# A change to a kernel

A Trainium2 kernel in raw Bass. Each change is traced through the code before it is run; then its result is given, and at the end why.

## The inputs

From the reference program:

~~~python
D_MODEL = 1024
BATCH = 1
SEQ = 256
DEPTH = 2
EPS = 1e-6
GLA_HEADS = 4
GLA_DK = 128
GLA_DV = 256
GLA_GATE_RANK = 16
GLA_GATE_TAU = 16.0
GLA_CHUNK = 64
GLA_PROJ = GLA_HEADS * (2 * GLA_DK + 2 * GLA_DV) + GLA_GATE_RANK
SWA_HEADS = 16
SWA_KV_HEADS = 4
SWA_GROUP = SWA_HEADS // SWA_KV_HEADS
SWA_HEAD_DIM = 64
SWA_WINDOW = 128
SWA_BLOCK = 128
ROT_DIM = SWA_HEAD_DIM // 4
ROPE_THETA = 500000.0
PEER_HEADS = 8
PEER_N_KEYS = 128
PEER_EXPERTS = PEER_N_KEYS * PEER_N_KEYS
PEER_TOPK = 16
PEER_QDIM = 256
PEER_BLOCK = 128
CHUNK = 64
Q_BLOCK = 128
D_FF = 4 * D_MODEL
A_HEADS = 4
A_DQK = 128
A_DV = D_MODEL // A_HEADS
B_HEADS = 8
B_NOPE = 128
B_ROPE = 64
B_VDIM = D_MODEL // B_HEADS
B_QLORA = 384
B_KVLORA = 256
ROPE_THETA_2 = 10000.0
N_A = DEPTH // 2
N_B = DEPTH - N_A
A_PROJ = A_HEADS * (2 * A_DQK + A_DV) + D_MODEL + 2 * A_HEADS
_drawn_inputs = setup_inputs
def setup_inputs(seed=0):
    out = dict(first_inputs(seed))
    for name, value in second_inputs(seed + 1).items():
        if name != "x":
            out[name + "_2"] = value
    return out
def setup_inputs(seed=0):
    import zlib
    import numpy as np
    out = dict(_drawn_inputs(seed))
    spreads = {}
    factors = {'norm_g': 3.314,
     'gla_b_g2': 4.359,
     'gla_norm_g': 7.062,
     'kv_mod_b': 6.407,
     'kv_norm_g': 8.0,
     'swa_sinks': 8.0,
     'mod_b_2': 2.682,
     'norm_g_2': 3.094,
     'a_head_norm_2': 8.0,
     'b_q_norm_2': 8.0,
     'kv_mod_b_2': 8.0,
     'kv_norm_2': 8.0,
     'kv_lora_norm_2': 8.0}
    for name, (base, spread) in spreads.items():
        noise = np.random.default_rng([zlib.crc32(name.encode()), seed]).standard_normal(out[name].shape)
        drawn = base * np.exp(spread * noise) if base else spread * noise
        out[name] = __import__('jax').numpy.asarray(drawn.astype(out[name].dtype))
    for name, factor in factors.items():
        out[name] = (out[name] * factor).astype(out[name].dtype)
    return out
~~~

## The kernel

This version passes the check below. Parts that the changes do not touch are left out, as marked.

~~~python
from contextlib import ExitStack
import numpy as np
import concourse.bass as bass
from concourse import mybir
from concourse.alu_op_type import AluOpType as ALU
ACT = mybir.ActivationFunctionType
AX = mybir.AxisListType.X
F32 = mybir.dt.float32
I32 = mybir.dt.int32
U32 = mybir.dt.uint32
F32R = mybir.dt.float32r
FP16 = mybir.dt.float16
P = 128
D = 1024
DC = D // P
SEQ = 256
NT = SEQ // P
EPS = 1e-6
SLAB = 2048
RING = 2
ROUTE_RING = 4
BANK = 512
# ... lines 23 to 25 left out
CHUNK = 64
SWA_H, SWA_KV, SWA_D = 16, 4, 64
PEER_H, KEYS, TOPK = 8, 128, 16
# ... lines 29 to 42 left out
START = {}
# ... lines 44 to 101 left out
def build(nc, io, marks):
    new_marks = {}
    with ExitStack() as ctx:
# ... lines 105 to 124 left out
        gate = sb("gate", [P, KEYS * SEQ])
        ring = sb("ring", [P, RING, SLAB])
# ... lines 127 to 141 left out
        after = sb("after", [P, 2 * P])
# ... lines 143 to 151 left out
        split_hi = sb("split_hi", [P, 2, D], F32R)
        split_lo = sb("split_lo", [P, 2, D], F32R)
# ... lines 154 to 159 left out
        gate_hi = sb("gate_hi", [P, 2, SEQ], F32R)
        gate_lo = sb("gate_lo", [P, 2, SEQ], F32R)
        c_loop = sb("c_loop", [P, D])[:, :]
        mod_w = sb("mod_w", [P, 2, D])
        class Area:
            def __init__(self, buf, at=0):
                self.buf, self.at = buf, at
            def take(self, *shape):
                n = int(np.prod(shape))
                ap = self.buf[:, self.at:self.at + n]
                self.at += n
# ... lines 171 to 179 left out
        common = Area(gate)
# ... lines 181 to 184 left out
        LAYER = common.at
        assert (LAYER, LAYER - DC * SEQ) == (LAYER_AT, Y_AT)
        fin_row = yT.rearrange("p a b -> p (a b)")[:, 0:D]
        kept = gate[:, LAYER:LAYER + NT * D].rearrange("p (a b) -> p a b", a=NT)
        vector_steps, scalar_steps, tensor_steps, gpsimd_steps = (
            sem("vector_steps"), sem("scalar_steps"), sem("tensor_steps"), sem("gpsimd_steps"))
        slab_landed = [[sem(f"slab_landed{j}_{e}") for e in range(2)] for j in range(RING)]
        slab_used = sem("slab_used")
        hi_made, lo_made = sem("hi_made"), sem("lo_made")
        gate_lo_made = sem("gate_lo_made")
        hi_free, lo_free = sem("hi_free"), sem("lo_free")
        x_kept, x_back = sem("x_kept"), sem("x_back")
        sems = {"V": vector_steps, "A": scalar_steps, "T": tensor_steps, "G": gpsimd_steps, "S": slab_used, "L": lo_free}
# ... lines 198 to 228 left out
            def wait_ge(self, semaphore, value):
                if self.seen.get(id(semaphore), 0) < value:
                    self.seen[id(semaphore)] = value
                    self.eng.wait_ge(semaphore, value)
# ... lines 233 to 241 left out
        G0 = Area(gate, LAYER)
# ... lines 243 to 248 left out
        GLA_AT = G0.at
        shift_mod = Area(gate, GLA_AT).take(DC, D)
        c_row = gate[:, KEYS * SEQ - D:KEYS * SEQ]
        dkv_w = gate[:, DKV_AT:DKV_AT + DKV]
        qb_rope_w = gate[:, QB_ROPE_AT:QB_ROPE_AT + QB_ROPE]
# ... lines 254 to 256 left out
        c2_row = gate[0:1, GLA_AT + DC * D + 2 * D:GLA_AT + DC * D + 3 * D]
# ... lines 258 to 381 left out
        def row_scalar(a, name, bank):
            for n in range(2):
                a.wait_ge(*when(f"{name}.sum{n}"))
                nc.scalar.activation(row[:, n * BANK:(n + 1) * BANK], ps[:, bank + n, :], ACT.Copy) \
# ... lines 386 to 389 left out
        def stats_scalar(a, name, after, src=None, n=D, parts=NT):
# ... lines 391 to 415 left out
        def norm_scalar(a, name, after):
# ... lines 417 to 419 left out
            nc.scalar.activation(xn[:, 1, :], x[:, 1, :], ACT.Copy, scale=stat[:, 49:50]) \
# ... lines 421 to 448 left out
        def first_turned_scalar(a):
            shift = PLACE[MOD1[0] + SH1]
            for c in range(DC):
# ... lines 452 to 456 left out
                if c % 2:
                    a.wait_ge(*when(f"n1.T{c}"))
                    nc.scalar.activation(gla_hi[:, c - 1:c + 1, :].rearrange("p a b -> p (a b)"),
                                         hT[:, c - 1:c + 1, :].rearrange("p a b -> p (a b)"), ACT.Copy) \
# ... lines 461 to 502 left out
        def slab(t, s):
            for e in range(2):
                t.eng.wait_ge(slab_landed[s % RING][e], 16 * (s // RING + 1))
            return ring[:, s % RING, :]
        def gemm_T(t, name, weights, blocks, chunks, src, ready, bank=0, nbanks=4):
            per = min(blocks, 4 if chunks == 3 else SLAB // (chunks * P))
            for b in range(blocks):
                s = START[weights] + b // per
                w = slab(t, s) if b % per == 0 else ring[:, s % RING, :]
# ... lines 512 to 515 left out
                for c in range(chunks):
                    for mark in ready(c):
                        t.wait_ge(*when(mark))
                    at = (b % per) * chunks * P + c * P
                    ins = nc.tensor.matmul(ps[:, bk, (b % 2) * SEQ:(b % 2 + 1) * SEQ], w[:, at:at + P], src[:, c, :],
# ... lines 521 to 527 left out
        def gemm_M(t, name, weights, chunks, per, width, src, ready, bank=0, last_by_tile=False):
# ... lines 529 to 534 left out
            def product(c, nb, i):
                n = min(BANK, width - nb * BANK)
                at = (c % per) * width + nb * BANK
                s = START[weights] + c // per
                return nc.tensor.matmul(ps[:, bank + 2 * nb + i, 0:n], src[:, c, i * P:(i + 1) * P],
                                        ring[:, s % RING, at:at + n], start=(c == 0), stop=(c == chunks - 1))
# ... lines 541 to 579 left out
        def tile_gemm_M(t, name, weights, slabs, hi, lo, hi_mark, lo_mark, banks, width=D, last_by_tile=False):
# ... lines 581 to 585 left out
            kinds = ((split_hi, hi), (split_hi, lo), (split_lo, hi))
            def product(b, w, src, n, nb, i):
                at_ = n * width + nb * BANK
                if b == n == 0 and w is split_hi and src is hi:
                    for mark in read[banks[2 * nb + i]]:
                        t.wait_ge(*when(mark))
                return nc.tensor.matmul(ps[:, banks[2 * nb + i], :], src[:, b * per + n, i * P:(i + 1) * P],
                                        w[:, b % 2, at_:at_ + BANK], start=(b == n == 0 and w is split_hi and src is hi),
                                        stop=True, skip_group_check=True)
            def full(ins, nb, i):
                if (nb, i) == (nbs - 1, NT - 1):
                    new_marks[f"{name}.full{2 * nb + i}"] = ("L", 2 + TILE0[weights] + tiles)
                    ins.then_inc(lo_free, 1)
                else:
                    ins.then_inc(tensor_steps, t.step(f"{name}.full{2 * nb + i}"))
            def ready(b, w, src):
                tile = TILE0[weights] + b
                t.eng.wait_ge(lo_made if w is split_lo else hi_made, tile + 1)
                for n in range(per):
                    t.wait_ge(*when((lo_mark if src is lo else hi_mark)(b * per + n)))
            if last_by_tile:
                for kind in (((split_hi, hi), (split_lo, hi)), ((split_hi, lo),)):
                    for b in range(2):
                        for w, src in kind:
# ... lines 610 to 613 left out
                            if w is split_lo:
                                ins.then_inc(lo_free, 1)
                            elif src is lo:
                                ins.then_inc(hi_free, 1)
            for b in range(2 if last_by_tile else 0, tiles - (2 if last_by_tile else 0)):
                for w, src in kinds:
                    ready(b, w, src)
                    if b == tiles - 1 and w is split_lo:
                        break
                    for n in range(per):
                        for nb in range(nbs):
                            for i in range(NT):
                                if b < tiles - 1 or n < per - 1 or src is hi:
                                    ins = product(b, w, src, n, nb, i)
                                if w is split_lo and n == nb == i == 0:
                                    ins.then_inc(hi_free, 1)
                if b < tiles - 1:
                    ins.then_inc(lo_free, 1)
            if not last_by_tile:
                b, n, end = tiles - 1, per - 1, (nbs - 1, NT - 1)
                places = [(nb, i) for nb in range(nbs) for i in range(NT)]
                for m in range(n):
                    for nb, i in places:
                        product(b, split_lo, hi, m, nb, i)
                for nb, i in places[:-1]:
                    product(b, split_lo, hi, n, nb, i)
                for nb, i in places:
                    ins = product(b, split_hi, lo, n, nb, i)
                    if (nb, i) != end:
                        full(ins, nb, i)
                ins.then_inc(hi_free, 1)
                full(product(b, split_lo, hi, n, *end), *end)
            if last_by_tile:
                for b in (tiles - 2, tiles - 1):
                    for w, src in kinds:
                        ready(b, w, src)
                        for nb in range(nbs):
                            ins = product(b, w, src, 0, nb, 0)
                            if b == tiles - 1 and w is split_lo:
                                full(ins, nb, 0)
                for nb in range(nbs):
                    for b in (tiles - 2, tiles - 1):
                        for w, src in kinds:
                            ins = product(b, w, src, 0, nb, 1)
                            if nb == nbs - 1 and src is lo:
                                ins.then_inc(hi_free, 1)
                        if nb == nbs - 1 and b == tiles - 2:
                            ins.then_inc(lo_free, 1)
                    full(ins, nb, 1)
        def turned_hi_scalar(a, name, dst, bank=0):
            for b in range(DC // 2):
                a.wait_ge(*when(f"{name}.turned{b}"))
                nc.scalar.activation(dst[:, 2 * b:2 * b + 2, :].rearrange("p a b -> p (a b)"), ps[:, bank + b, :], ACT.Copy) \
# ... lines 667 to 696 left out
        def stat_col(s, kind, i, nb=0):
# ... lines 698 to 724 left out
        def tile_norm_scalar(a, name, x_name, between=None):
            tile_squares_scalar(a, name, 1, x_name, between)
            a.wait_ge(*when(f"{name}.rstd1"))
            nc.scalar.activation(xn[:, 1, half(1)], x[:, 1, half(1)], ACT.Copy, scale=stat_col(1, "rstd", 1)) \
# ... lines 729 to 745 left out
        def added_vector(v, name, i, nb, returned=0, rstd=None):
# ... lines 747 to 898 left out
        S1 = Area(gate, GLA_AT)
# ... lines 900 to 911 left out
        assert S1.at == GLA_LO_AT
        o_ = S1.take(NT, D)
        assert S1.at <= KEYS * SEQ
# ... lines 915 to 1000 left out
        def gla_scalar(a):
            a.wait_ge(*when("gl.full"))
            nc.scalar.activation(glT[0:16, :], ps[0:16, 4, 0:SEQ], ACT.Copy).then_inc(scalar_steps, a.step("glT"))
            splits_scalar(a, "gla_qk", 0, 2)
            def out(g):
                a.wait_ge(*when(f"gla_qk.full{g}"))
                dst = (q if g < 2 else k)[:, 2 * (g % 2):2 * (g % 2) + 2, :].rearrange("p a b -> p (a b)")
                nc.scalar.activation(dst, ps[:, g, :], ACT.Copy).then_inc(scalar_steps, a.step(f"gla_qk.out{g}"))
# ... lines 1009 to 1034 left out
            for g in range(4):
                a.wait_ge(*when(f"gla_v.full{g}"))
                nc.scalar.activation(v_[:, g % 2, (g // 2) * BANK:(g // 2 + 1) * BANK], ps[:, g, :], ACT.Copy) \
                    .then_inc(scalar_steps, a.step(f"gla_v.out{g}"))
            for i in range(NT):
                a.wait_ge(*when(f"gla.kd_turned{i}"))
                nc.scalar.activation(kd[:, i, :, :].rearrange("p a b -> p (a b)"), ps[:, 4 + i, :], ACT.Copy) \
# ... lines 1042 to 1049 left out
            for i in range(NT):
                for g in range(2):
# ... lines 1052 to 1057 left out
                    nc.scalar.activation(o_[:, i, g * BANK:(g + 1) * BANK], ps[:, bk, :], ACT.Copy) \
# ... lines 1059 to 1062 left out
        def gla_vector(v):
# ... lines 1064 to 1147 left out
            for n in range(NCH - 1):
                bk = 4 + 2 * (n % 2)
                v.wait_ge(*when(f"gla.kv{n}"))
                for h in range(H_GLA):
# ... lines 1152 to 1154 left out
                    else:
                        at = (n + 1) * CHUNK - 1
                        ins = nc.vector.scalar_tensor_tensor(out=state[:, n, h, :], in0=state[:, n - 1, h, :],
                                                             scalar=e_pos[:, h, at:at + 1], in1=src,
# ... lines 1159 to 1182 left out
        scores = gate[:, SCORES:].rearrange("p (t g n) -> p t g n", t=NT, g=2 * PEER_H)
        peer_qT = gate[:, 80 * SEQ:(80 + 2 * PEER_H) * SEQ].rearrange("p (g n) -> p g n", g=2 * PEER_H)
# ... lines 1185 to 1189 left out
        B = Area(small, A.at)
# ... lines 1191 to 1200 left out
        assert A.at <= 4224
# ... lines 1202 to 1214 left out
        assert A.at <= 4224
# ... lines 1216 to 1221 left out
        assert B.at <= 4224
        def split_gemm_T(t, name, weights, blocks, hi, lo, nbanks=4, source=None):
            for b in range(blocks):
# ... lines 1225 to 1230 left out
                t.eng.wait_ge(hi_made, tile + 1)
                tile = TILE0[weights] + b
                def passes(w, part, src, chunks=range(DC)):
                    for c in chunks:
                        t.wait_ge(*when(f"{source or name}.{part}{c}"))
                        ins = nc.tensor.matmul(out, w[:, b % 2, c * P:(c + 1) * P], src[:, c, :],
                                               start=(c == 0 and w is split_hi and src is hi),
                                               stop=(c == DC - 1 and w is split_lo))
                        if b and c == 0 and w is split_lo:
                            ins.then_inc(hi_free, 1)
                    return ins
                passes(split_hi, "hi", hi)
                if b:
                    passes(split_hi, "lo", lo)
                t.eng.wait_ge(lo_made, tile + 1)
                if b:
                    passes(split_lo, "hi", hi).then_inc(lo_free, 1)
                else:
                    passes(split_lo, "hi", hi, range(DC - 1))
                    passes(split_hi, "lo", lo).then_inc(hi_free, 1)
                    passes(split_lo, "hi", hi, range(DC - 1, DC)).then_inc(lo_free, 1)
                if b % 2:
                    new_marks[f"{name}.full{b // 2}"] = ("L", 2 + tile + 1)
                    free[bk] = [f"{name}.out{b // 2}"]
        def peer_score_tensor(t, l):
            split_gemm_T(t, f"pq{l}", f"peer_q{l}", 2 * PEER_H, hT_hi, hT_lo)
            for i in range(NT):
                for g in range(2 * PEER_H):
                    bk = 4 + (4 * i + g // 4) % 4
                    if g % 4 == 0:
                        for mark in free[bk]:
                            t.wait_ge(*when(mark))
                        t.wait_ge(*when(f"pq{l}.out{min(7, 2 * (g // 4) + 1)}"))
                    ins = nc.tensor.matmul(ps[:, bk, (g % 4) * KEYS:(g % 4 + 1) * KEYS], peer_qT[:, g, i * P:(i + 1) * P],
                                           subk[:, l, g % 2, :], start=True, stop=True)
                    if g % 4 == 3:
                        ins.then_inc(tensor_steps, t.step(f"sc{l}.full{i}{g // 4}"))
                        free[bk] = [f"sc{l}.out{i}{g // 4}"]
            for b in range(4):
                for mark in free[b]:
                    t.wait_ge(*when(mark))
            first_tile = TILE0[f"u{l}"]
            def u_slab(i, j):
                t.eng.wait_ge(u_drained, i * 8 + (l * 68 + j + 1))
                for e in range(2):
                    tile = first_tile + 2 * j + e
                    out = ps[:, j % 4, e * SEQ:(e + 1) * SEQ]
                    t.eng.wait_ge(hi_made, i * 16 + (tile + 1))
                    for part in (hT_hi, hT_lo):
                        for c in range(DC):
                            nc.tensor.matmul(out, split_hi[:, e, c * P:(c + 1) * P], part[:, c, :],
                                             start=(part is hT_hi and c == 0), stop=False)
                    t.eng.wait_ge(lo_made, i * 16 + (tile + 1))
                    for c in range(DC):
                        ins = nc.tensor.matmul(out, split_lo[:, e, c * P:(c + 1) * P], hT_hi[:, c, :],
                                               start=False, stop=(c == DC - 1))
                        if c == 0:
                            ins.then_inc(hi_free, 1)
                    ins.then_inc(lo_free, 1)
            with t.eng.Fori(0, PAIRED_FROM // 8) as i:
                for j in range(8):
                    u_slab(i, j)
            def paired_tile(i, j, e):
                tile = first_tile + 2 * j + e
                bank = (2 * j + e) % 4
                t.eng.wait_ge(hi_made, i * 16 + (tile + 1))
                for c in range(DC):
                    nc.tensor.matmul(ps[:, bank, :].rearrange("p (a n) -> p a n", a=2), split_hi[:, e, c * P:(c + 1) * P],
                                     h_parts[:, :, c, :], start=(c == 0), stop=False, skip_group_check=True)
                t.eng.wait_ge(lo_made, i * 16 + (tile + 1))
                for c in range(DC):
                    ins = nc.tensor.matmul(ps[:, bank, SEQ:2 * SEQ], split_lo[:, e, c * P:(c + 1) * P], hT_hi[:, c, :],
                                           start=False, stop=(c == DC - 1), skip_group_check=True)
                    if c == 0:
                        ins.then_inc(hi_free, 1)
                ins.then_inc(lo_free, 1)
            t.eng.wait_ge(u_drained, l * 68 + PAIRED_FROM + 2)
            for slab in range(PAIRED_FROM, 64):
                if slab == TURN_AT:
                    peer_turn_tensor(t, l)
                if slab >= ROUTES_FROM:
                    routes_group_tensor(t, 2 * l * GROUPS + slab - ROUTES_FROM)
                t.eng.wait_ge(u_added, l * PAIRED + slab - PAIRED_FROM + 1)
                if slab == PAIRED_FROM + 1:
                    t.eng.wait_ge(u_drained, l * 68 + PAIRED_FROM + 4)
                for e in range(2):
                    paired_tile(slab // 8, slab % 8, e)
            t.seen.clear()
        def split_hi_scalar(a, name, i, j, e, per=4):
# ... lines 1320 to 1331 stand in the diff
                    tile = TILE0[name] + 2 * j + e
                    g.wait_ge(lo_made, tile)
                    g.wait_ge(hi_made, tile + 1)
                    g.wait_ge(lo_free, tile + 1)
                    nc.gpsimd.tensor_tensor(split_lo[:, e, :], ring[:, (START[name] + j) % RING, e * D:(e + 1) * D],
                                            split_hi[:, e, :].bitcast(F32), ALU.subtract).then_inc(lo_made, 1)
        def routes_gpsimd(g, l):
            g.eng.wait_ge(routes_cleared[l], 16 * CLEARS)
            routes = io["routes"][l].rearrange("a p t -> (a p t)").unsqueeze(1)
            for b in range(BATCHES):
                g.wait_ge(*when(f"weights{l}.{b}"))
                for hh in range(PER):
                    g.wait_ge(routes_added, 16 * TOPK * ((l * BATCHES + b) * PER + hh))
                    for k in range(TOPK):
                        n = hh * TOPK + k
                        g.eng.indirect_dma_start(
                            out=routes,
                            out_offset=bass.IndirectOffsetOnAxis(ap=r_index[:, b, n:n + 1].bitcast(U32), axis=0),
                            in_=r_weight[:, b, n:n + 1], in_offset=None, compute_op=ALU.add) \
                            .then_inc(routes_added, 16)
            g.wait_ge(routes_added, 16 * HK * (l + 1))
            g.wait_ge(*when(f"sel{l}.turned"))
            for slab in range(ROUTE_RING):
                g.eng.dma_start(route_in[slab], routes_of(l, slab)).then_inc(first_routes_landed, 16)
        def routes_of(l, slab):
            return io["routes"][l][2 * slab:2 * slab + 2].rearrange("a p t -> p a t")
        def route_load_scalar(a, l, slab):
            a.eng.dma_start(route_in[slab % ROUTE_RING], routes_of(l, slab)).then_inc(route_landed[slab % ROUTE_RING], 16)
        def split_lo_vector(v, name, i, j, e):
            tile = TILE0[name] + 2 * j + e
            v.eng.wait_ge(hi_made, i * 16 + (tile + 1))
            v.eng.wait_ge(lo_free, i * 16 + (tile + 1))
            if name in ("v0", "v1"):
                nc.vector.tensor_tensor(gate_lo[:, e, :], at(gate, i, 16 * SEQ, (2 * j + e) * SEQ, SEQ),
                                        gate_hi[:, e, :].bitcast(F32), ALU.subtract).then_inc(gate_lo_made, 1)
            nc.vector.tensor_tensor(split_lo[:, e, :], ring[:, (START[name] + j) % RING, e * D:(e + 1) * D],
                                    split_hi[:, e, :].bitcast(F32), ALU.subtract).then_inc(lo_made, 1)
        def peer_score_scalar(a, l):
            tile_norm_scalar(a, f"n2_{l}", ("gla_out", "swa_out")[l],
                             lambda: split_hi_scalar(a, f"peer_q{l}", 0, 0, 0))
            a.wait_ge(x_kept, 64 * (l + 1))
            for c in range(DC):
                chunk_scalar(a, f"n2_{l}", hT_hi, c, 4, scale_c, MOD1[l] + SH2, f"pq{l}.hi{c}")
            split_hi_scalar(a, f"peer_q{l}", 0, 0, 1)
            for g in range(8):
                for e in range(2):
                    if g < 7:
                        split_hi_scalar(a, f"peer_q{l}", 0, g + 1, e)
                a.wait_ge(*when(f"pq{l}.full{g}"))
                nc.scalar.activation(peer_qT[:, 2 * g:2 * g + 2, :].rearrange("p a b -> p (a b)"),
                                     ps[:, g % 4, :], ACT.Copy).then_inc(scalar_steps, a.step(f"pq{l}.out{g}"))
            for j in range(4):
                nc.scalar.activation(stat[:, 60 + j:61 + j], zeros[:, 0:1], ACT.Copy).then_inc(u_drained, 1)
            for i in range(NT):
                if i:
                    for e in range(2):
                        split_hi_scalar(a, f"u{l}", 0, 0, e, 8)
                    if l:
                        a.wait_ge(*when(f"side{SIDE.index(MOD1[1] + G2) * DC + DC - 1}"))
                    else:
                        a.eng.wait_ge(first_mod_used, FIRST_CHUNKS + (FIRST_STRIPS - 2) * DC)
                for g in range(4):
                    a.wait_ge(*when(f"sc{l}.full{i}{g}"))
                    nc.scalar.activation(scores[:, i, 4 * g:4 * g + 4, :].rearrange("p a b -> p (a b)"),
                                         ps[:, 4 + g, :], ACT.Copy).then_inc(scalar_steps, a.step(f"sc{l}.out{i}{g}"))
            def drain(i, j):
                a.eng.wait_ge(lo_free, i * 16 + (TILE0[f"u{l}"] + 2 * j + 4))
                nc.scalar.activation(at(gate, i, 16 * SEQ, 2 * j * SEQ, 2 * SEQ), ps[:, j % 4, :], ACT.Gelu) \
                    .then_inc(u_drained, 1)
            def late_copy(i, j):
                a.eng.wait_ge(lo_free, i * 16 + (TILE0[f"u{l}"] + 2 * j + 4))
                a.eng.wait_ge(u_drained, i * 8 + (l * 68 + j + 4))
                bank = 2 * (j % 2)
                nc.scalar.activation(u_part[:, :, :], ps[:, bank:bank + 2, 0:SEQ], ACT.Copy).then_inc(u_copied, 1)
            def late_gelu(i, j):
                a.eng.wait_ge(u_added, i * 8 + (l * PAIRED + j - PAIRED_FROM + 3))
                nc.scalar.activation(at(gate, i, 16 * SEQ, 2 * j * SEQ, 2 * SEQ),
                                     u_part[:, :, :].rearrange("p a n -> p (a n)"), ACT.Gelu).then_inc(u_drained, 1)
            def weights_exp(b):
                a.wait_ge(*when(f"chosen{l}.{b}"))
# ... lines 1412 to 1431 left out
            slot = START[f"v{l}"] % RING
            def first_hi(e):
                a.eng.wait_ge(slab_landed[slot][e], 16 * (START[f"v{l}"] // RING + 1))
                a.eng.wait_ge(hi_free, first_tile + e + 1)
                nc.scalar.activation(split_hi[:, e, :], ring[:, slot, e * D:(e + 1) * D], ACT.Copy).then_inc(hi_made, 1)
# ... lines 1437 to 1440 left out
            a.eng.wait_ge(hi_free, first_tile + 2)
            for e in range(2):
                nc.scalar.activation(gate_hi[:, e, :], gate[:, e * SEQ:(e + 1) * SEQ], ACT.Copy) \
                    .then_inc(scalar_steps, a.step(f"v{l}.gate_hi{e}"))
# ... lines 1445 to 1540 left out
        def hot_merge_vector(v, n):
            odd, g = n // GROUPS % 2, n % GROUPS
            v.eng.wait_ge(routes_full, n + 1)
            dst = gate[:, :].rearrange("p (n t) -> p n t", t=SEQ)[:, odd * HALF:(odd + 1) * HALF,
# ... lines 1545 to 1679 left out
        def at(ap2d, i, step, off, n):
            if isinstance(i, int):
                return ap2d[:, i * step + off:i * step + off + n]
            return ap2d[:, bass.ds(i * step + off, n)]
        def routes_merge_vector(v, l, slab):
# ... lines 1685 to 1689 left out
            dst = gate[:, 2 * slab * SEQ:(2 * slab + 2) * SEQ].rearrange("p (a t) -> p a t", t=SEQ)[:, :, 0:P]
# ... lines 1691 to 1697 left out
        def first_slab_vector(v, l):
            first_tile, slot = TILE0[f"v{l}"], START[f"v{l}"] % RING
            def less(e):
                v.eng.wait_ge(hi_made, first_tile + e + 1)
                v.eng.wait_ge(lo_free, first_tile + e + 1)
                nc.vector.tensor_tensor(split_lo[:, e, :], ring[:, slot, e * D:(e + 1) * D],
                                        split_hi[:, e, :].bitcast(F32), ALU.subtract).then_inc(lo_made, 1)
            less(0)
            for e in range(2):
                v.wait_ge(*when(f"v{l}.gate_hi{e}"))
                nc.vector.tensor_tensor(gate_lo[:, e, :], gate[:, e * SEQ:(e + 1) * SEQ],
                                        gate_hi[:, e, :].bitcast(F32), ALU.subtract).then_inc(gate_lo_made, 1)
            u_sum_vector(v, l, PAIRED - 1)
            less(1)
        STRIP_CHUNKS = [[0], [1], [2], [3, 4], [5], [6], [7], []]
        def strip_part_vector(v, l, i, j):
            for k in STRIP_CHUNKS[j]:
                strip_chunk_vector(v, l, i - 4, k)
            if j == 7:
                strip_store_vector(v, l, i - 4)
        def peer_routes_vector(v, l):
            groups = (2 * l + 1) * GROUPS
            routes_merge_vector(v, l, 0)
            first_slab_vector(v, l)
            routes_group_vector(v, groups)
            routes_merge_vector(v, l, 1)
            for slab in range(1, 64):
                if slab < 63:
                    routes_merge_vector(v, l, slab + 1)
                if slab < 32 and slab % 2 == 0:
                    routes_group_vector(v, groups + slab // 2)
                for e in range(2):
                    split_lo_vector(v, f"v{l}", slab // 8, slab % 8, e)
                if slab < 32 and slab % 2:
                    if slab == 1:
                        v.eng.wait_ge(u_drained, (l + 1) * 68)
                    hot_merge_vector(v, groups + slab // 2)
                if slab >= 32:
                    strip_part_vector(v, l, slab // 8, slab % 8)
                if slab == 31:
                    v.eng.wait_ge(lo_free, TILE0[f"v{l}"] + 2 + LAYER // SEQ)
                    if l == 0:
                        first_strip_made(v, G2)
                    row_from_col(v, f"g2_{l}", modc[:, PLACE[MOD1[l] + G2], :], 5, "V")
                if slab == 57:
                    row_store(v, f"g2_{l}", 5)
                if l and slab == 58:
                    row_from_col(v, "fin", col("fin"), 5, "V")
                if l and slab == 61:
                    row_store(v, "fin", 5, fin_row)
            v.seen.clear()
        def peer_out_tensor(t, l):
            first_tile = TILE0[f"v{l}"]
            def first_slab():
                for e in range(2):
                    t.eng.wait_ge(hi_made, first_tile + e + 1)
                    t.wait_ge(*when(f"v{l}.gate_hi{e}"))
                    for nb in range(2):
                        if e == 0:
                            t.eng.wait_ge(u_added, (l + 1) * PAIRED + 1 + nb)
                        for w, g in ((split_hi, gate_hi), (split_hi, gate_lo), (split_lo, gate_hi)):
                            if g is gate_lo:
                                t.eng.wait_ge(gate_lo_made, TILES * l + e + 1)
                            if w is split_lo:
                                t.eng.wait_ge(lo_made, first_tile + e + 1)
                            for n in range(NT):
                                ins = product(e, w, g, n, nb, e == 0 and (w, g) == (split_hi, gate_hi))
                                if nb and g is gate_lo and n == NT - 1:
                                    ins.then_inc(hi_free, 1)
                    ins.then_inc(lo_free, 1)
            def body(i):
                for j in range(8):
                    if isinstance(i, int) and i == j == 0:
                        first_slab()
                        continue
                    if isinstance(i, int) and i < 4 and j % 2:
                        routes_group_tensor(t, (2 * l + 1) * GROUPS + 4 * i + j // 2)
                    if l and isinstance(i, int) and (i, j) == (7, 4):
                        row_from_col(t, "fin", None, 5, "T")
                    if isinstance(i, int) and i == j == 7:
# ... lines 1778 to 1797 stand in the diff
                                        start=opens, stop=True, skip_group_check=True)
            def last_slab():
                kinds = ((split_hi, gate_hi), (split_hi, gate_lo), (split_lo, gate_hi))
                for e in range(2):
                    tile = first_tile + TILES - 2 + e
                    t.eng.wait_ge(hi_made, tile + 1)
                    t.eng.wait_ge(gate_lo_made, TILES * (l + 1) - 1 + e)
                    for w, g in kinds:
                        if w is split_lo:
                            t.eng.wait_ge(lo_made, tile + 1)
                        for nb in range(2):
                            ins = product(e, w, g, 0, nb)
                            if e and w is split_lo:
                                ins.then_inc(tensor_steps, t.step(f"peer{l}.res.full{2 * nb}"))
                for nb in range(2):
                    for e in range(2):
                        for w, g in kinds:
                            ins = product(e, w, g, 1, nb)
                            if nb and g is gate_lo:
                                ins.then_inc(hi_free, 1)
                        if nb:
                            ins.then_inc(lo_free, 1)
                    if nb == 0:
                        ins.then_inc(tensor_steps, t.step(f"peer{l}.res.full1"))
            for i in range(4):
                body(i)
            with t.eng.Fori(4, 7) as i:
                body(i)
            t.seen.clear()
            row_from_col(t, f"g2_{l}", None, 5, "T")
            body(7)
            t.seen.clear()
            new_marks[f"peer{l}.full"] = new_marks[f"peer{l}.res.full3"] = ("L", 2 + first_tile + TILES)
            for b in range(4):
                free[b] = [f"peer{l}.res.out{b}"]
        def peer_out_scalar(a, l):
            for slab in range(1, 64):
                if slab == 32:
                    a.eng.wait_ge(banks_free, (2 * l + 2) * GROUPS + 2)
                a.wait_ge(routes_merged, 64 * l + slab + 1)
                if slab + ROUTE_RING < 64:
                    route_load_scalar(a, l, slab + ROUTE_RING)
                for e in range(2):
                    split_hi_scalar(a, f"v{l}", slab // 8, slab % 8, e, 8)
                if slab == 2:
                    if l == 0:
                        trig_scalar(a)
                    table_ahead_scalar(a, ACT.Sqrt)
            a.seen.clear()
        def peer_out_vector(v, l):
            v.eng.wait_ge(strip_stored, (l + 1) * LOOP_STRIPS + 1)
            tile_residual_vector(v, f"peer{l}.res", ("n1_1", "fin")[l], (1, 0)[l], returned=l + 1)
        def double_norm_vector(v, name, gain, sc, sh, gain2, sc2, bank, strips):
            tile_norm_vector(v, name)
            for s in strips:
                side_strip_made(v, s)
            scale_vector(v, name, scale_c2, gain2, sc2)
            scale_vector(v, f"{name}.own", scale_c, gain, sc)
            v.wait_ge(vector_steps, v.n)
            for c in range(DC):
                chunk_vector(v, name, hT, c, bank, scale_c, sh, f"{name}.T{c}")
        def rope_vector(v, buf, i, half, off, tmp):
            heads = buf.shape[1]
            x1, x2 = buf[:, :, 0:half], buf[:, :, half:2 * half]
            s, c = (trig[:, n, i, off:off + half].unsqueeze(1).to_broadcast([P, heads, half]) for n in range(2))
            t4 = [tmp[:, n * heads * half:(n + 1) * heads * half].rearrange("p (h d) -> p h d", h=heads)
                  for n in range(4)]
            v.wait_ge(vector_steps, v.n)
            for dst, a, b in zip(t4, (x1, x2, x2, x1), (c, s, c, s)):
                nc.vector.tensor_tensor(dst, a, b, ALU.mult).then_inc(vector_steps, v.step())
            v.wait_ge(vector_steps, v.n)
            nc.vector.tensor_tensor(x1, t4[0], t4[1], ALU.subtract).then_inc(vector_steps, v.step())
            nc.vector.tensor_tensor(x2, t4[2], t4[3], ALU.add).then_inc(vector_steps, v.step())
        def copy_scalar(a, name, dsts, bank, func=ACT.Copy, width=BANK):
            for n, dst in enumerate(dsts):
                a.wait_ge(*when(f"{name}.full{n}"))
                nc.scalar.activation(dst, ps[:, bank(n), 0:width], func) \
                    .then_inc(scalar_steps, a.step(f"{name}.out{n}"))
        def token_tiles(buf, width=D):
            return [buf[:, n % 2, (n // 2) * BANK:min(width, (n // 2 + 1) * BANK)]
# ... lines 1878 to 2034 left out
        W = Area(gate, LAYER)
# ... lines 2036 to 2041 left out
        assert W.at == SWA_OWN_AT
        swa = Attention("swa", SWA_H, W, (6, 7, 0, 1, 2, 3, 4, 5))
        assert W.at <= KEYS * SEQ
        assert W.at == SWA_KV_AT
        part_tmp = gate[:, W.at + DC * SEQ:W.at + DC * SEQ + 2 * SEQ].rearrange("p (a b) -> p a b", a=2)
        assert W.at + DC * SEQ + 2 * SEQ <= KEYS * SEQ - 2 * D
# ... lines 2048 to 2185 left out
        L = Area(gate, LAYER)
# ... lines 2187 to 2199 left out
        ml_tmp = gate[:, L.at + 2 * DC * SEQ:L.at + 3 * DC * SEQ].rearrange("p (a b) -> p a b", a=DC)
        assert L.at == ML_AT and L.at + 3 * DC * SEQ <= KEYS * SEQ - 3 * D
        assert L.at <= KEYS * SEQ
# ... lines 2203 to 2242 left out
        def mlstm_scalar(a):
# ... lines 2244 to 2254 left out
            for n in range(4):
# ... lines 2256 to 2260 left out
                nc.scalar.activation((ml_q, ml_k)[n // 2][:, 2 * (n % 2):2 * (n % 2) + 2, :].rearrange("p a b -> p (a b)"),
                                     ps[:, n, :], ACT.Copy).then_inc(scalar_steps, a.step(f"ml_qk.out{n}"))
# ... lines 2263 to 2409 left out
        MLP = Area(gate, LAYER)
        hid = MLP.take(4, 2 * SEQ)
        assert MLP.at <= MLP_ROOM
# ... lines 2413 to 2419 left out
        def mlp_tensor(t, l):
# ... lines 2421 to 2424 left out
            def first_tile_tensor(tile, out):
                t.eng.wait_ge(hi_made, tile + 1)
                def passes(w, part, src, chunks):
                    for c in chunks:
                        t.wait_ge(*when(f"m2_{l}.{part}{c}"))
                        ins = nc.tensor.matmul(out, w[:, 0, c * P:(c + 1) * P], src[:, c, :],
                                               start=(c == 0 and w is split_hi and src is mlp_hi),
                                               stop=(c == DC - 1 and w is split_lo))
                    return ins
                t.eng.wait_ge(lo_made, tile + 1)
                for c in range(DC):
                    passes(split_hi, "hi", mlp_hi, range(c, c + 1))
                    if c < DC - 1:
                        passes(split_lo, "hi", mlp_hi, range(c, c + 1))
                passes(split_hi, "lo", mlp_lo, range(DC)).then_inc(hi_free, 1)
                passes(split_lo, "hi", mlp_hi, range(DC - 1, DC)).then_inc(lo_free, 1)
            def ffn1_step(i):
                for j in range(4):
                    t.eng.wait_ge(mlp_drained, i * 4 + (l * 20 + j + 1))
                    for e in range(2):
# ... lines 2445 to 2449 left out
                        t.eng.wait_ge(hi_made, i * 8 + (tile + 1))
                        for part in (mlp_hi, mlp_lo):
                            for c in range(DC):
                                nc.tensor.matmul(out, split_hi[:, e, c * P:(c + 1) * P], part[:, c, :],
                                                 start=(part is mlp_hi and c == 0), stop=False)
                        t.eng.wait_ge(lo_made, i * 8 + (tile + 1))
                        for c in range(DC):
                            ins = nc.tensor.matmul(out, split_lo[:, e, c * P:(c + 1) * P], mlp_hi[:, c, :],
                                                   start=False, stop=(c == DC - 1))
                            if c == 0:
                                ins.then_inc(hi_free, 1)
                        ins.then_inc(lo_free, 1)
# ... lines 2462 to 2468 left out
            def product(first, e, w, h, c0, n, nb):
                return nc.tensor.matmul(ps[:, 4 + 2 * nb + n, :], h[:, c0, n * P:(n + 1) * P],
                                        w[:, e, nb * BANK:(nb + 1) * BANK],
                                        start=(first and h is hid_hi and w is split_hi),
                                        stop=True, skip_group_check=True)
            kinds = ((split_hi, hid_hi), (split_hi, hid_lo), (split_lo, hid_hi))
            def step(i):
                for j in range(4):
# ... lines 2477 to 2480 left out
                    for e in range(2):
                        tile = TILE0[f"ffn2_{l}"] + 2 * j + e
                        c0 = 2 * j + e
                        t.eng.wait_ge(hi_made, i * 8 + (tile + 1))
                        for w, h in kinds:
                            if w is split_lo:
                                t.eng.wait_ge(lo_made, i * 8 + (tile + 1))
                            for nb in range(2):
                                for n in range(NT):
                                    ins = product(i == 0 and c0 == 0, e, w, h, 8 * i + c0, n, nb)
                                    if w is split_lo and nb == 0 and n == 0:
                                        ins.then_inc(hi_free, 1)
                        ins.then_inc(lo_free, 1)
            def last_slab(c0):
                for e in range(2):
                    tile = TILE0[f"ffn2_{l}"] + c0 + e
                    t.eng.wait_ge(hi_made, tile + 1)
                    for w, h in kinds:
                        if w is split_lo:
                            t.eng.wait_ge(lo_made, tile + 1)
                        for nb in range(2):
                            ins = product(False, e, w, h, c0 + e, 0, nb)
                            if e and w is split_lo:
                                ins.then_inc(tensor_steps, t.step(f"f2_{l}.full{2 * nb}"))
                for nb in range(2):
                    for e in range(2):
                        for w, h in kinds:
                            ins = product(False, e, w, h, c0 + e, 1, nb)
                            if nb and h is hid_lo:
                                ins.then_inc(hi_free, 1)
                        if nb:
                            ins.then_inc(lo_free, 1)
# ... lines 2513 to 2523 left out
        def mlp_scalar(a, l, after_):
            for j in range(4):
                nc.scalar.activation(stat[:, 60 + j:61 + j], zeros[:, 0:1], ACT.Copy).then_inc(mlp_drained, 1)
# ... lines 2527 to 2530 left out
            def drain(i, j):
                a.eng.wait_ge(lo_free, i * 8 + (TILE0[f"ffn1_{l}"] + 2 * j + 4))
# ... lines 2533 to 2542 left out
            for j in range(4):
# ... lines 2544 to 2546 left out
                if j:
                    a.eng.wait_ge(lo_free, TILE0[f"ffn1_{l}"] + 2 * j + 2)
                    nc.scalar.activation(hid[:, j - 1, :], ps[:, j - 1, :], ACT.Relu).then_inc(mlp_drained, 1)
            for j in range(4):
                for e in range(2):
                    split_hi_scalar(a, f"ffn1_{l}", 1, j, e)
                if j == 0:
                    a.eng.wait_ge(lo_free, TILE0[f"ffn1_{l}"] + 10)
# ... lines 2555 to 2571 left out
        def mlp_vector(v, l):
# ... lines 2573 to 2591 left out
            def less(i, j, e):
                tile = TILE0[f"ffn1_{l}"] + 2 * j + e
                v.eng.wait_ge(hi_made, i * 8 + (tile + 1))
                v.eng.wait_ge(lo_free, i * 8 + (tile + 1))
                nc.vector.tensor_tensor(split_lo[:, e, :], ring[:, (START[f"ffn1_{l}"] + j) % RING, e * D:(e + 1) * D],
                                        split_hi[:, e, :].bitcast(F32), ALU.subtract).then_inc(lo_made, 1)
# ... lines 2598 to 2623 left out
        M_ = Area(gate, LAYER)
# ... lines 2625 to 2640 left out
        assert M_.at <= QB_ROPE_AT
# ... lines 2642 to 2684 left out
        def mla_scalar(a):
# ... lines 2686 to 2690 left out
            for i in range(NT):
                a.wait_ge(*when(f"dkv.full{i}"))
                nc.scalar.activation(ckv[:, i, LORA_KV:], ps[:, 6 + i, LORA_KV:LORA_KV + ROPE], ACT.Copy) \
# ... lines 2694 to 2779 left out
        def _(sp):
# ... lines 2781 to 2800 left out
            for k, (a, end, tiles) in enumerate(spans):
                for s in (a, a + 1):
                    for e in range(2):
                        if k:
                            before, _, tiles_before = spans[k - 1]
                            sp.wait_ge(*used_up(before, tiles_before, s - RING - before, e))
                        sp.dma_start(ring[:, s % RING, halves[e]], io["stream"][s, :, halves[e]]) \
                            .then_inc(slab_landed[s % RING][e], 16)
# ... lines 2809 to 2817 left out
                if end - a > 4:
                    def pair(i):
                        for j in range(RING):
                            for e in range(2):
                                sp.wait_ge(*used_up(a, tiles, i * RING + (j - RING), e))
                                sp.dma_start(ring[:, (a + j) % RING, halves[e]],
                                             io["stream"][bass.ds(i * RING + (a + j), 1), :, halves[e]]
                                             .rearrange("a p n -> (a p) n")) \
                                    .then_inc(slab_landed[(a + j) % RING][e], 16)
                    if a == START["u0"]:
# ... lines 2828 to 2831 left out
                        with sp.Fori(1 + CLEARS // 2, (end - a) // RING) as i:
                            pair(i)
                    else:
                        with sp.Fori(1, (end - a) // RING) as i:
                            pair(i)
                for s in range(a + ((end - a) // RING * RING if end - a > 4 else RING), end):
                    for e in range(2):
                        sp.wait_ge(*used_up(a, tiles, s - RING - a, e))
                        sp.dma_start(ring[:, s % RING, halves[e]], io["stream"][s, :, halves[e]]) \
                            .then_inc(slab_landed[s % RING][e], 16)
# ... lines 2842 to 2847 left out
        def _(pool):
            g = Steps(pool, "G")
            constants_gpsimd(g)
            for free_at_first in (hi_free, lo_free, banks_free, u_added):
# ... lines 2852 to 2859 left out
            for l in range(2):
# ... lines 2861 to 2871 left out
                pool.wait_ge(lo_free, TILE0[f"v{l}"] + 2 + (LAYER + NT * D) // SEQ)
# ... lines 2873 to 2929 left out
        per = 4 if k == LORA_Q else SLAB // b.shape[2]
# ... lines 2931 to 3014 left out
~~~

## The check

Each version is built for the chip and then run in the instruction-level simulator with its race detector on. The run must end, and the outputs must be finite and agree with the reference within bounds. A version can fail by a data race, a semaphore race, a deadlock, NaN or inf, wrong values, a read of memory that it has not written, or a refusal by the build. The simulator fills memory that was never written with NaN and refuses most reads of bytes that still belong to an earlier tile. The race detector takes semaphore waits and drains, with what follows from them, as order. Queue order serves between TensorE's matmuls and transposes, except in the row-tile case below; on another engine it does not order a compute instruction's write after an earlier compute instruction's read, whatever the distance. It also counts as data races, when nothing orders them, two engines on one PSUM bank and 32-partition quadrant, reads included; two matmuls from different row tiles of one tiling mode into one bank and quadrant; and two Pool instructions in which different Q7 cores both read or both write the same 16 partitions, the cores being counted from each operand's start partition. A wait on an engine's compute instruction covers its earlier compute instructions. Most reads of SBUF or PSUM bytes last written under another tensor's name are refused, padding included.

## Change 1, to the kernel above

~~~diff
--- before.py
+++ after.py
@@ -1320,12 +1320,13 @@
             tile = TILE0[name] + 2 * j + e
             s = START[name] + j
             slot = s % RING
+            a.eng.wait_ge(slab_landed[slot][e], i * (8 * per) + 16 * (s // RING + 1))
+            a.eng.wait_ge(hi_free, i * (2 * per) + (tile + 1))
+            ins = nc.scalar.activation(split_hi[:, e, :], ring[:, slot, e * D:(e + 1) * D], ACT.Copy)
             if name in ("v0", "v1"):
                 a.eng.wait_ge(lo_free, i * (2 * per) + (tile + 1))
-                nc.scalar.activation(gate_hi[:, e, :], at(gate, i, 2 * per * SEQ, (2 * j + e) * SEQ, SEQ), ACT.Copy)
-            a.eng.wait_ge(slab_landed[slot][e], i * (8 * per) + 16 * (s // RING + 1))
-            a.eng.wait_ge(hi_free, i * (2 * per) + (tile + 1))
-            nc.scalar.activation(split_hi[:, e, :], ring[:, slot, e * D:(e + 1) * D], ACT.Copy).then_inc(hi_made, 1)
+                ins = nc.scalar.activation(gate_hi[:, e, :], at(gate, i, 2 * per * SEQ, (2 * j + e) * SEQ, SEQ), ACT.Copy)
+            ins.then_inc(hi_made, 1)
         def split_lo_gpsimd(g, name, slabs):
             for j in range(slabs):
                 for e in range(2):
@@ -1778,20 +1779,21 @@
                         last_slab()
                         continue
                     tile = first_tile + 2 * j
-                    def four(e, w, g, frees=None):
+                    def four(e, w, g):
                         for n in range(NT):
                             for nb in range(2):
                                 ins = product(e, w, g, n, nb)
-                        if frees is not None:
-                            ins.then_inc(frees, 1)
+                                if n == 0 and nb == 0 and w is split_lo:
+                                    ins.then_inc(hi_free, 1)
+                        return ins
                     for e in range(2):
                         t.eng.wait_ge(hi_made, i * 16 + (tile + e + 1))
                         four(e, split_hi, gate_hi)
                     for e in range(2):
                         t.eng.wait_ge(gate_lo_made, i * 16 + (TILES * l + 2 * j + e + 1))
-                        four(e, split_hi, gate_lo, hi_free)
+                        four(e, split_hi, gate_lo)
                         t.eng.wait_ge(lo_made, i * 16 + (tile + e + 1))
-                        four(e, split_lo, gate_hi, lo_free)
+                        four(e, split_lo, gate_hi).then_inc(lo_free, 1)
             def product(e, w, g, n, nb, opens=False):
                 return nc.tensor.matmul(ps[:, 2 * nb + n, :], g[:, e, n * P:(n + 1) * P],
                                         w[:, e, nb * BANK:(nb + 1) * BANK],
~~~

### Trace

1. The diff, in order.
 - Hunk 1, `split_hi_scalar`: for `v0`/`v1` the ring-to-`split_hi` copy now comes first, behind `slab_landed` and `hi_free`. The `lo_free` wait and the `gate_hi` copy follow, and `hi_made` is incremented by the last copy.
 - Hunk 2a, `four`: the `frees` argument is gone. `hi_free` is incremented by the n=0, nb=0 matmul when `w is split_lo`, and `ins` is returned.
 - Hunk 2b, the calls: the `gate_lo` pass increments nothing, and the last `split_lo` matmul increments `lo_free`. PSUM banks 0 to 3 are read and written as before. No shape changes.

2. Other names through `split_hi_scalar`. For `peer_q`, `u` and `ffn1`, the `if` is skipped. The waits are `slab_landed`, then `hi_free`, then the copy with `hi_made`. That is the old sequence exactly.

3. Meaning of the counters. `new_marks[f"{name}.full..."] = ("L", 2 + tile + 1)` shows that `lo_free` starts at 2 and gains one per tile. The loop `for free_at_first in (hi_free, lo_free, ...)` treats `hi_free` the same way. Hence `hi_free >= tile + 1` means 2 + (tile - 1), so tiles through tile-2, the previous user of slot e, are released.

4. Does `hi_made` now cover both buffers? The increment sits on the `gate_hi` copy, after the `split_hi` copy on the same ScalarE queue. The Trainium skill's PSUM page calls the ScalarE queue strict FIFO, and the check counts a wait on a compute instruction as covering that engine's earlier compute instructions. TensorE waits `hi_made >= i*16 + tile+e+1` before `four(e, split_hi, gate_hi)`. VectorE waits it in `split_lo_vector` before reading either buffer. Both bytes are ready.

5. Write of `split_hi[:, e]` against VectorE's earlier read. Before the change the `lo_free` wait came ahead of this write, and it now comes after. VectorE's subtract for tile-2 reads `split_hi[:, e, :].bitcast(F32)`. Can the new copy overwrite it?
 - The new `hi_free` increment is on the first `split_lo` matmul, placed after `t.eng.wait_ge(lo_made, i * 16 + (tile + e + 1))`.
 - `lo_made` is incremented by that very subtract.
 - The chain is subtract, `lo_made`, matmul, `hi_free`, copy. It holds in every `four` trip, so the moved wait is replaced by this one.

6. The same write against TensorE reads of `split_hi[:, e]`. They are `four(e, split_hi, gate_hi)` in the first e loop and `four(e, split_hi, gate_lo)` just before. Both are issued before the incrementing matmul. The Trainium skill's TensorE page says matmuls start and end in program order, so all eight matmuls reading this slot are finished. The remaining three `split_lo` matmuls read `split_lo` and `gate_hi` only.

7. First trips, slab 0 and slab 1. Let F = first_tile. Slab 0 uses `first_slab`, which the diff leaves alone, with its early form: `if nb and g is gate_lo and n == NT - 1`. Slab 1, e=0 is tile F+2 and waits `hi_free >= F+3`, released by slab 0 e=0.
 - Is VectorE's `less(0)` finished by then? The nb=0 round already went through `split_lo`, with `wait_ge(lo_made, first_tile + e + 1)`. The increment occurs in round nb=1, later on the queue, so `less(0)` is covered.
 - For e=1, tile F+3 waits `hi_free >= F+4`. The e=1 nb=0 round waits `lo_made >= F+2`, which is `less(1)`. The nb=1 `gate_lo` matmul with n=1 is also the last reader of `split_hi[:, e]`, so nothing is left open.

8. Write of `gate_hi[:, e]`. Its readers for tile-2 are the TensorE `split_hi`/`gate_hi` pass, the `split_lo`/`gate_hi` pass, and VectorE's `gate_lo` subtract. The copy still waits `lo_free >= i*16 + tile+1` directly ahead of it. `lo_free` is on the last matmul of the `split_lo` pass (n=1, nb=1), and TensorE waited `gate_lo_made` and `lo_made` before it. Early release of `hi_free` does not let this write through.

9. Writes of `gate_lo` and `split_lo`. VectorE waits `hi_made` and `lo_free >= tile+1` before both. The `gate_lo` pass of tile-2 precedes the `lo_free` matmul. These are unchanged.

10. Middle trip, i=4 in the Fori, j=0. Tile F+64, e=0, waits `hi_free` 4*16+F+1 = F+65, meaning 2 + (F+63), through tile F+62. That is slab 31 e=0, incremented in body(3), j=7. On the TensorE side slab 32 e=0 waits `hi_made >= 64+F+1`. Each `four` pair yields one `hi_free` and one `lo_free` per tile, so 16 of each per i, as the factor requires.

11. Last trip. Slab 63 e=0 is tile F+126 and waits for tile F+124, slab 62, released through `four`. `last_slab` increments `hi_free` once for each e in the nb=1 round, after `lo_made` waits in the nb=0 round. The total stays 128, so the constants of the next GEMM still match.

12. Could the later `hi_free` make a cycle? ScalarE for slab j+1, e=0 needs the first `split_lo` matmul of slab j, e=0. That needs `lo_made` for slab j, which needs slab j's `hi_made` and slab j-1's `lo_free`. ScalarE has already issued slab j. The old code demanded slab j's `lo_free`, a later event, before making the same tile, so ScalarE now waits for nothing beyond the old set. On TensorE, both `hi_made` of slab j are waited first, and ScalarE needs only slab j-1's releases for them.

13. The ring slot. ScalarE's read is covered by `hi_made`, and VectorE's by `lo_made`. The body of `used_up` is left out. Were it keyed to `hi_free` or `lo_free`, each now implies both reads; were it keyed to `lo_made`, the increment still follows them. A later `hi_free` cannot stall the slab it needs, since that slab has already landed.

14. Reuse of the `gate` area behind the loop. VectorE waits `lo_free` at TILE0+2+LAYER/SEQ, and Pool a similar count. Each `lo_free` still follows `hi_made` (now on the `gate` read itself) and `gate_lo_made`, so both readers of `gate` are finished.

15. Increments. `hi_free` and `lo_free` go on different matmuls (first and fourth of the pass), each semaphore raised by TensorE in queue order. `ins` is bound on both branches of hunk 1. Operands, dtypes and `start` flags are the same, so sums in banks 0 to 3 keep their order.

16. Weighing. The riskiest access is the early `split_hi` copy, no longer behind `lo_free`. It is closed by `t.eng.wait_ge(lo_made, ...)` ahead of the matmul that raises `hi_free`, and in the first and last slabs by the nb=0 round. No fault was met in the printed lines, so the forecast is that the version runs and agrees.

Verdict before the run: it passes the check (chance of passing: 93 in 100).

### Result

The version passed the check. It also gave the right result on a Trainium2 chip.

## Why change 1 passed

A near version failed with a data race:

~~~text
RaceCondition: Single-core race (core 0)
WRITE(split_hi) without proper synchronization with prior op READ(split_hi) which is DVE instruction #946, but this WRITE is only synchronized with DVE instructions through #945.
Prior Instruction I-8655 : DVE TensorTensor out=[dt.float32r@split_lo_set:[[2048, 128], [1, 1024]]] in=[dt.float32@ring_set+2048:[[4096, 128], [1, 1024]], dt.float32@split_hi_set:[[2048, 128], [1, 1024]]] op=AluOpType.subtract  update:S[lo_made]++1
Current Instruction I-3476 : ACT Activation wait:S[hi_free]>=181 out=[dt.float32r@split_hi_set:[[2048, 128], [1, 1024]]] in=[dt.float32@ring_set:[[4096, 128], [1, 1024]], 0, 1, 0] func=ActivationFunctionType.Copy 
~~~

From that version to this one:

~~~diff
--- before.py
+++ after.py
@@ -1780,10 +1780,11 @@
                         continue
                     tile = first_tile + 2 * j
-                    def four(e, w, g, frees=None):
+                    def four(e, w, g):
                         for n in range(NT):
                             for nb in range(2):
                                 ins = product(e, w, g, n, nb)
-                        if frees is not None:
-                            ins.then_inc(frees, 1)
+                                if n == 0 and nb == 0 and w is split_lo:
+                                    ins.then_inc(hi_free, 1)
+                        return ins
                     for e in range(2):
                         t.eng.wait_ge(hi_made, i * 16 + (tile + e + 1))
@@ -1791,7 +1792,7 @@
                     for e in range(2):
                         t.eng.wait_ge(gate_lo_made, i * 16 + (TILES * l + 2 * j + e + 1))
-                        four(e, split_hi, gate_lo, hi_free)
+                        four(e, split_hi, gate_lo)
                         t.eng.wait_ge(lo_made, i * 16 + (tile + e + 1))
-                        four(e, split_lo, gate_hi, lo_free)
+                        four(e, split_lo, gate_hi).then_inc(lo_free, 1)
             def product(e, w, g, n, nb, opens=False):
                 return nc.tensor.matmul(ps[:, 2 * nb + n, :], g[:, e, n * P:(n + 1) * P],
~~~

The easiest place to break is the `split_hi` copy in `split_hi_scalar`. It now runs on `slab_landed` and `hi_free` alone, because `lo_free` guards only the later `gate_hi` copy. VectorE's subtract for tile-2 still reads the same `split_hi[:, e, :]`.

In the passing version `hi_free` rises on the first `split_lo` matmul, which sits behind `t.eng.wait_ge(lo_made, i * 16 + (tile + e + 1))`. That subtract raises `lo_made`, so `hi_free` carries the read. TensorE's own eight reads of the slot come earlier in its queue.

The near version raised `hi_free` on the last matmul of `four(e, split_hi, gate_lo, hi_free)`, before the `lo_made` wait. Its message names the pair: a DVE subtract that reads `split_hi` and updates `lo_made`, and the ScalarE copy waiting `S[hi_free]>=181`. The write was ordered only through DVE #945, while the subtract is #946. #945 is likely the `gate_lo` subtract just ahead of it, reached through `gate_lo_made`.

The check's rule decides: only semaphore waits and drains, with what follows from them, order these engines. `first_slab` raises `hi_free` in the nb=1 round, after the `lo_made` wait of nb=0; `last_slab` raises it in the nb=1 round of its second loop, after the `lo_made` waits of its first loop.

The trace in hindsight. The forecast was right. Step 5 decided it: subtract, `lo_made`, matmul, `hi_free`, copy. The near version's message confirms that this chain carries the weight. Steps 7 and 11 covered the edge slabs and step 8 covered `gate_hi`.

Steps 11 and 16 misplace one thing: in `last_slab` the `lo_made` waits are not in an nb=0 round but in the first loop over `e`, ahead of its nb loop. They still come before both `hi_free` increments, so the conclusion holds. 

Recounted: eight reads of `split_hi` per tile before the increment; 16 increments of each semaphore per `i`; F+65 for slab 32, released by slab 31; 128 in all.

Step 13 rested on the left-out body of `used_up` and argued by cases. The pass settles that doubt for the checker, along with the cycle asked about in step 12. The chip result was also right.

To carry over. When a wait on one semaphore is moved behind a buffer's overwrite, list every engine that reads the buffer and check that the increment behind the remaining wait comes after each of those reads, through a wait or, for the incrementing engine's own compute reads, in its queue, with the increment on a compute instruction or behind a drain. Here VectorE's subtract was covered only once `hi_free` rose behind the `lo_made` wait.
